# A change to a kernel

A Trainium2 kernel in raw Bass for eight cores. Each change is traced through the code before it is run; then its result is given, and at the end why.

## The inputs

From the reference program:

~~~python
D_MODEL = 1024
BATCH = 8
SEQ = 4096
DEPTH = 1
MEM_LEN = 256
MIX_WIDTH = D_MODEL
A_WIDTH = MIX_WIDTH // 2
B_WIDTH = MIX_WIDTH - A_WIDTH
A_HEADS = 4
A_HEAD_DIM = A_WIDTH // A_HEADS
B_HEADS = 4
CHUNK = 128
CONV_W = 3
IN_A = 2 * A_WIDTH
IN_B = 3 * B_WIDTH
IN_TOTAL = IN_A + IN_B
X_HEADS = 4
X_HEAD_DIM = D_MODEL // X_HEADS
D_FF = ((8 * D_MODEL // 3 + 255) // 256) * 256
EPS = 1e-6
kernel_name = "hybrid_sgu_shortconv_xattn_layer"
def setup_inputs(seed: int = 0) -> dict:
    key = jax.random.key(seed)
    ks = jax.random.split(key, 24)
    f32 = jnp.float32
    nrm = lambda k, shape, scale: jax.random.normal(k, shape, f32) * scale
    gain = lambda k, n: 1.0 + 0.02 * jax.random.normal(k, (n,), f32)
    return {
        "x": jax.random.normal(ks[0], (BATCH, SEQ, D_MODEL), f32),
        "mem": jax.random.normal(ks[1], (BATCH, MEM_LEN, D_MODEL), f32),
        "ln_mix_g": gain(ks[2], D_MODEL),
        "w_in": nrm(ks[3], (D_MODEL, IN_TOTAL), D_MODEL ** -0.5),
        "sgu_ln_g": gain(ks[4], A_WIDTH),
        "sgu_ln_b": nrm(ks[5], (A_WIDTH,), 0.02),
        "w_spatial": nrm(ks[6], (A_HEADS, CHUNK, CHUNK), CHUNK ** -0.5),
        "b_spatial": 1.0 + nrm(ks[7], (A_HEADS, CHUNK), 0.02),
        "conv_w": nrm(ks[8], (CONV_W, B_WIDTH), CONV_W ** -0.5),
        "grp_norm_a": gain(ks[9], A_WIDTH),
        "grp_norm_b": gain(ks[10], B_WIDTH),
        "w_out": nrm(ks[11], (MIX_WIDTH, D_MODEL), MIX_WIDTH ** -0.5),
        "ln_attn_g": gain(ks[12], D_MODEL),
        "ln_mem_g": gain(ks[13], D_MODEL),
        "w_q": nrm(ks[14], (D_MODEL, D_MODEL), D_MODEL ** -0.5),
        "w_kv": nrm(ks[15], (D_MODEL, 2 * D_MODEL), D_MODEL ** -0.5),
        "w_o": nrm(ks[16], (D_MODEL, D_MODEL), D_MODEL ** -0.5),
        "ln_ffn_g": gain(ks[17], D_MODEL),
        "w_gate_up": nrm(ks[18], (D_MODEL, 2 * D_FF), D_MODEL ** -0.5),
        "w_down": nrm(ks[19], (D_FF, D_MODEL), D_FF ** -0.5),
        "ln_final_g": gain(ks[20], D_MODEL),
    }
~~~

## The kernel

This version passes the check below. Parts that the changes do not touch are left out, as marked.

~~~python
import numpy as np
import concourse.bass as bass
import concourse.mybir as mybir
from concourse.bass_utils import run_bass_kernel_spmd
from itertools import count
F32 = mybir.dt.float32
BF16 = mybir.dt.bfloat16
U8 = mybir.dt.uint8
AF = mybir.ActivationFunctionType
ALU = mybir.AluOpType
AX = mybir.AxisListType
D = 1024
# ... lines 13 to 15 left out
MEM = 256
DFF = 2816
KF = DFF // 128
# ... lines 19 to 27 left out
    def wait_ge(self, sem, n):
        if n > self.seen.get(sem.name, 0):
            self.seen[sem.name] = n
            self.e.wait_ge(sem, n)
def build_program():
    nc = bass.Bass("TRN2", target_bir_lowering=False)
    x_d = nc.dram_tensor("x", [128, NS, 8, T], F32, kind="ExternalInput").ap()
    mem_d = nc.dram_tensor("mem", [128, 8, MEM], F32, kind="ExternalInput").ap()
# ... lines 36 to 41 left out
    w_o_d = nc.dram_tensor("w_o", [2, 128, 8, 512], F32, kind="ExternalInput").ap()
# ... lines 43 to 48 left out
    fold_d = nc.dram_tensor("fold", [4, 128, 8, 512], BF16, kind="Internal").ap()
# ... lines 50 to 75 left out
    o_h = alloc(KF * 1024)
# ... lines 77 to 82 left out
    def view(off, dt, *shape):
        n = 1
        for s_ in shape:
            n *= s_
        ap = big[:, off:off + n * (2 if dt == BF16 else 4)].bitcast(dt)
        if len(shape) == 2:
            ap = ap.rearrange("p (a b) -> p a b", a=shape[0])
        elif len(shape) == 3:
            ap = ap.rearrange("p (a b c) -> p a b c", a=shape[0], b=shape[1])
        return ap
# ... lines 93 to 114 left out
    xnA = view(o_xa, BF16, 8, 512)
    xnB = view(o_xb, BF16, 8, 512)
    hb = view(o_h, BF16, KF, 512)
    a = o_scr
    ynb = view(a, BF16, 8, 512)
    vnb = view(a + 8192, BF16, 4, 512)
    ybb = view(a + 12288, F32, 4, 512)
    ub = view(a + 20480, F32, 4, 512)
    vgb = view(a + 28672, F32, 4, 512)
    gcb = view(a + 28672, F32, 2, 512)
    tb = view(a + 32768, F32, 2, 512)
    zb = view(a + 36864, F32, 2, 514)
    pTb = view(a, BF16, 4, 1024)
    pTk = pTb.rearrange("p t (k c) -> p t k c", k=8)
    pb = view(a + 8192, F32, 2, 1024)
# ... lines 130 to 140 stand in the diff
    sq0 = view(a + 32768, BF16, 8, 512)
    hvg = [view(a + 8192 * b, F32, 4, 512) for b in range(2)]
    hub = [view(x2 + 8192 * b, F32, 4, 512) for b in range(2)]
    hyb = [view(a + 16384 + 8192 * b, F32, 4, 512) for b in range(2)]
    hvn = [view(a + 32768 + 4096 * b, BF16, 4, 512) for b in range(2)]
    hyn = [[hvn[b][:, c, :] for c in range(4)] +
           [view(x2 + 4096 * b + 1024 * c, BF16, 512) for c in range(4)] for b in range(2)]
    hp = view(a + 32768, F32, 2, 1024)
    hpn = [view(x2 + 8192 * b, BF16, 4, 1024) for b in range(2)]
# ... lines 150 to 156 stand in the diff
        return ps[:, b * 512:(b + 1) * 512]
    def pair(t):
        b = 4 + 2 * (t % 2)
        return ps[:, b * 512:(b + 2) * 512]
    def sems(names):
        return [nc.alloc_semaphore(n) for n in names.split()]
    (pe_v, pe_u, pe_gc, pe_val, pe_gb, pe_sp, pe_wout, pe_score, pe_tr, pe_vo, pe_gate, pe_up, pe_down, pe_sum,
     pe_E, pe_kv, pe_qk, pe_vof) = sems(
        "pe_v pe_u pe_gc pe_val pe_gb pe_sp pe_wout pe_score pe_tr pe_vo pe_gate pe_up pe_down pe_sum "
        "pe_E pe_kv pe_qk pe_vof")
    (act_sq0, act_r0, act_ln, act_rstd, act_ls, act_gv, act_gu, act_vn, act_gc, act_tap, act_psq, act_p0, act_qsq, act_q0, act_exp, act_tr, act_silu,
     act_kv, act_qk, act_vof, act_gx) = sems(
        "act_sq0 act_r0 act_ln act_rstd act_ls act_gv act_gu act_vn act_gc act_tap act_psq act_p0 act_qsq act_q0 act_exp act_tr act_silu "
        "act_kv act_qk act_vof act_gx")
    (dve_sq0, dve_sx, dve_sf, dve_so, dve_sa, dve_sb, dve_bn, dve_mv, dve_nm, dve_zp, dve_z, dve_t1,
     dve_t2, dve_gb, dve_sm, dve_ga, dve_rw, dve_gx, dve_mx, dve_nb, dve_rc, dve_pn, dve_rv, dve_mul, dve_rd,
     dve_padd, dve_qadd, dve_wt, dve_idb, dve_E, dve_mem, dve_vof) = sems(
        "dve_sq0 dve_sx dve_sf dve_so dve_sa dve_sb dve_bn dve_mv dve_nm dve_zp dve_z dve_t1 "
        "dve_t2 dve_gb dve_sm dve_ga dve_rw dve_gx dve_mx dve_nb dve_rc dve_pn dve_rv dve_mul dve_rd "
        "dve_padd dve_qadd dve_wt dve_idb dve_E dve_mem dve_vof")
# ... lines 177 to 185 left out
    out_fold = sems("out_fold0 out_fold1 out_fold2 out_fold3")
# ... lines 187 to 221 left out
        return 3 + 2 * i if i < NS - 2 else 2 * NS - 2 + (i - NS + 2)
    def p_head(cls, b, c):
        if cls in "ab":
            return 4 * c + 2 * b - 4 + (cls == "a")
        return {"t": 12, "f": 26}[cls] + 7 * b + c - 1
    def p_head_first(cls, b):
        return {"b": 1, "a": 2}[cls] + 2 * b if cls in "ab" else {"t": 5, "f": 7}[cls] + b
    def acc_head(cls, b):
        if b == 0:
            return acc[:, 0 if cls in "at" else 1, :]
        return acc[:, 0, :] if cls == "f" else sg[:, 0 if cls in "at" else 1, :]
    ACB_HEAD = {("a", 0): 0, ("b", 0): 1, ("a", 1): 2, ("b", 1): 3, ("t", 0): 0, ("t", 1): 2, ("f", 0): 1, ("f", 1): 0}
    def in_xn(m):
        return 16 * (m // 3 + (m % 3 == 2))
    def gu_bank(j, hf):
# ... lines 237 to 243 stand in the diff
        @block.tensor
        def _(e):
            pe = Waits(e)
            n_sum = [0]
            def product(out, ws, xk, done, first=None):
                nk = len(ws)
                for k in range(nk):
                    if first is not None:
                        first(k)
                    ins = e.matmul(out, lhsT=ws[k], rhs=xk[k], start=(k == 0), stop=(k == nk - 1))
                ins.then_inc(done, 1)
            def r1(n, k, *shape):
                g = g1(n, k)
                if k >= 8:
                    pe.wait_ge(in_fold[k - 8], 16 * (n - 1))
# ... lines 259 to 273 left out
            def v(n, j):
# ... lines 275 to 279 left out
                product(bank(4 + j), [xnA[:, k, j * 128:(j + 1) * 128] for k in range(8)],
                        [w[:, k, :] for k in range(8)], pe_v)
            def u(n, m):
                w = r1(n, 1, 8, 512)
                pe.wait_ge(act_gv, 4 * n + m + 1)
                product(bank(4 + m), [w[:, k, m * 128:(m + 1) * 128] for k in range(8)], xa, pe_u)
            def gc(n, m):
# ... lines 287 to 289 left out
                elif m == 1:
                    pe.wait_ge(dve_z, 4 * n + 1)
                elif m == 2:
# ... lines 293 to 295 left out
                product(bank((4, 5, 6, 5)[m]), [w[:, k, 0:128] for k in range(8)], xa, pe_gc)
            def val(n, m):
# ... lines 298 to 300 left out
                elif m == 1:
                    pe.wait_ge(dve_gb, 4 * n + 1)
                elif m == 2:
                    pe.wait_ge(dve_gb, 4 * n + 2)
                else:
                    pe.wait_ge(act_gc, 4 * n + 3)
                product(bank((5, 6, 7, 6)[m]), [w[:, k, 128:256] for k in range(8)], xa, pe_val)
            def gb(n, m):
# ... lines 309 to 311 left out
                elif m == 1:
                    pe.wait_ge(dve_sm, 4 * n + 1)
                elif m == 2:
# ... lines 315 to 317 left out
                product(bank((6, 7, 4, 7)[m]), [w[:, k, 256:384] for k in range(8)], xa, pe_gb)
            def sp(n, h):
# ... lines 320 to 322 left out
                elif h == 1:
                    pe.wait_ge(act_gc, 4 * n + 1)
                elif h == 2:
# ... lines 326 to 367 left out
            def wout(n, m):
# ... lines 369 to 371 left out
                elif m % 2:
# ... lines 373 to 378 left out
                mc = (m % 4) * 128
                product(bank(4 + m % 4), [w[:, k, mc:mc + 128] for k in range(8)], [ynb[:, k, :] for k in range(8)],
                        pe_wout, first)
            def score(n, t):
# ... lines 383 to 386 left out
                else:
                    pe.wait_ge(act_exp, 4 * n + t - 1)
# ... lines 389 to 393 left out
                ins.then_inc(pe_score, 1)
# ... lines 395 to 403 left out
            def vo(n, m):
                w = r1(n, 10 + m // 4, 8, 512)
                pe.wait_ge(act_tr, 4 * n + 4)
                if m < 4:
                    pe.wait_ge(act_exp, 4 * n + 4)
                else:
                    pe.wait_ge(dve_rv, 8 * n + m - 3)
                mc = (m % 4) * 128
                product(bank(4 + m % 4), [w[:, k, mc:mc + 128] for k in range(8)], [pTk[:, :, k, :] for k in range(8)],
                        pe_vo)
            def g(i, j):
# ... lines 415 to 419 left out
                for hf, done in ((0, pe_gate), (1, pe_up)):
                    at = 2 * j + hf
                    if j in (9, 10):
                        if i == 0:
                            pe.wait_ge(dve_rv, 16)
                        elif n < NS:
                            pe.wait_ge((dve_gb, act_gc, dve_z, dve_gb)[at - 18], 4 * n + (3 if at == 18 else 4))
                        else:
                            pe.wait_ge(dve_rv, 8 * n)
                    elif at < 3:
                        if i == 0:
                            pe.wait_ge(act_vof, 8)
                            pe.wait_ge(dve_vof, 8)
# ... lines 433 to 437 left out
                    product(bank(gu_bank(j, hf)), [w[:, hf, k, q:q + 128] for k in range(8)], xb, done, scaled)
            def d(i, m):
# ... lines 440 to 443 left out
                product(bank(d_bank(m)), [w[:, k, :] for k in range(KF)], [hb[:, k, :] for k in range(KF)], pe_down,
# ... lines 445 to 463 left out
            def hv(b, j):
                first = None
                if b == 0:
                    pe.wait_ge(dve_sx, 8 * min(j + 1, 3))
                    if j == 0:
                        def first(k):
                            if k == 0:
                                pe.wait_ge(in_wv, 16)
                            elif k == 4:
# ... lines 473 to 480 left out
                product(out, [xn[b][:, k, j * 128:(j + 1) * 128] for k in range(8)], [w[:, k, :] for k in range(8)],
                        pe_v, first)
            def hu(b, m):
# ... lines 484 to 489 left out
                else:
# ... lines 491 to 493 left out
                    else:
                        pe.wait_ge((act_gc, dve_z, dve_gb)[m], 1)
                    out = bank((5, 6, 7, 0)[m])
                product(out, [w[:, k, m * 128:(m + 1) * 128] for k in range(8)], xh[b], pe_u)
            def hgc_(k):
# ... lines 499 to 503 left out
                elif k == 1:
# ... lines 505 to 507 left out
                product(bank(4 if k else 5), [w[:, q, 0:128] for q in range(8)], xh[b], pe_gc)
            def hval(k):
# ... lines 510 to 513 left out
                elif k == 1:
# ... lines 515 to 517 left out
                product(bank(5 if k else 6), [w[:, q, 128:256] for q in range(8)], xh[b], pe_val)
            def hgb(k):
# ... lines 520 to 523 left out
                elif k == 1:
                    pe.wait_ge(act_gu, 6)
                else:
                    pe.wait_ge(dve_gb, k)
                product(bank(6 if k else 7), [w[:, q, 256:384] for q in range(8)], xh[b], pe_gb)
# ... lines 529 to 539 left out
            def hwout(b, m):
# ... lines 541 to 543 left out
                else:
                    pe.wait_ge((act_gc, dve_z, dve_gb, dve_sm)[m], 8)
# ... lines 546 to 550 left out
                mc = (m % 4) * 128
                product(bank(4 + m % 4), [w[:, k, mc:mc + 128] for k in range(8)], hyn[b], pe_wout, first)
            def hscore(b, t):
# ... lines 554 to 557 left out
                else:
                    pe.wait_ge(act_exp, 4 * b + t - 1)
                b2 = pair(t)
                for k in range(8):
                    for hf in range(2):
                        ins = e.matmul(b2[:, hf * 512:(hf + 1) * 512], lhsT=xn[b][:, k, t * 128:(t + 1) * 128],
                                       rhs=qkr[hf][:, k, :], start=(k == 0), stop=(k == 7))
                ins.then_inc(pe_score, 1)
            def htr(b, t):
                pe.wait_ge(dve_pn, 4 * b + t + 1)
                pe.wait_ge(act_tr, 4 * b + t)
                pe.wait_ge(act_ln, n_sum[0])
                pe.wait_ge(dve_idb, 1)
                b3 = bank(3).bitcast(BF16)
                for k in range(8):
# ... lines 573 to 584 stand in the diff
                product(bank(4 + m % 4), [vor[m // 4][:, k, mc:mc + 128] for k in range(8)],
                        [hpk[b][:, :, k, :] for k in range(8)], pe_vo)
            def kv(c):
                w = ring2((0, 1, 4, 5)[c // 4], 8, 512)
                pe.wait_ge(dve_mem, 8)
                if c < 3:
                    pe.wait_ge(act_gv if c else act_gu, 5 + c if c else 8)
                elif c == 8:
                    pe.wait_ge(act_qk, 16)
                elif c % 8 >= 3:
                    pe.wait_ge(act_kv, c - 2)
                mc = (c % 4) * 128
                product(bank(c % 8 % 3)[:, 0:MEM], [w[:, k, mc:mc + 128] for k in range(8)],
                        [memn[:, k, :] for k in range(8)], pe_kv)
            def qk(f):
                half, fc = divmod(f, 8)
                w = ring2(2 + half, 4, 1024)
                pe.wait_ge(act_kv, 8)
                pe.wait_ge(act_qk, f - 2)
                b = bank(f % 3)
                for hh in range(2):
                    for kk in range(2):
                        ins = e.matmul(b[:, hh * 256:(hh + 1) * 256],
                                       lhsT=w[:, hh * 2 + kk, fc * 128:(fc + 1) * 128],
                                       rhs=KVT[:, half * 4 + hh * 2 + kk, :], start=(kk == 0), stop=(kk == 1))
                ins.then_inc(pe_qk, 1)
            def vof(f):
                half, hm = divmod(f, 8)
# ... lines 613 to 623 stand in the diff
                for _ in range(n):
                    e.matmul(bank(0)[:, 0:128], lhsT=ones, rhs=ones, start=True, stop=True)
            def warm(out, freed, at, n):
                pe.wait_ge(freed, at)
                pe.wait_ge(dve_wt, 1)
                for _ in range(n):
                    e.matmul(out, lhsT=ones, rhs=wTm.rearrange("p a b -> p (a b)"), start=True, stop=True)
            def rw_sums():
                pe.wait_ge(dve_wt, 1)
                pe.wait_ge(act_ln, 1)
                for h in range(4):
                    ins = e.matmul(bank(3)[:, h * 128:(h + 1) * 128], lhsT=ones, rhs=wTm[:, h, :], start=True,
                                   stop=True)
                ins.then_inc(pe_E, 1)
            pe.wait_ge(pool_ones, 1)
# ... lines 639 to 656 left out
            for k in range(8):
                if k:
                    hgc_(k)
                    if k == 2:
# ... lines 661 to 663 left out
                        e.matmul(bank(3)[:, 0:MEM], lhsT=ones, rhs=acb[:, 2, 0:MEM], start=True,
# ... lines 665 to 669 left out
                if k == 3:
                    warm(bank(3), act_ln, n_sum[0], 6)
                if 3 <= k < 7:
                    kv(2 * k - 6)
                    kv(2 * k - 5)
            sum_head("a", 0, 10)
            for f in range(3):
                qk(f)
            warm(bank(4), act_gc, 8, 7)
            for f in range(3, 6):
                qk(f)
            sum_head("b", 0, 10)
            for f in range(6, 10):
                qk(f)
            sum_head("a", 1, 12)
            for f in range(10, 13):
                qk(f)
            sum_head("b", 1, 12)
            for f in range(13, 16):
                qk(f)
            for m in range(8):
# ... lines 691 to 732 stand in the diff
            sum_head("f", 0, 33)
            for m in range(1, 8):
                hvo(1, m)
            for i in range(NS):
                n = i + 1
                if i == 0:
                    for j in range(8):
                        g(0, j)
                    sum_head("f", 1, 40)
                    g(0, 8)
                    sum_x(2)
                    for j in range(9, 22):
                        g(0, j)
                    for m in range(8):
                        d(0, m)
# ... lines 748 to 770 left out
                sp(n, 0)
                sp(n, 1)
# ... lines 773 to 777 left out
                sp(n, 2)
                sp(n, 3)
# ... lines 780 to 832 left out
        def _(e):
# ... lines 834 to 875 left out
                    square(acc[:, 2, 0:cols], src, act_q0)
                else:
                    k += c - 1
                    act.wait_ge(dve_qadd, k - 1)
                    square(sqq[:, k % 2, 0:cols], src, act_qsq)
            def gv(n, j):
                act.wait_ge(pe_v, 4 * n + j + 1)
                act.wait_ge(dve_z if j < 2 else dve_ga, 4 * n)
                e.activation(out=vgb[:, j, :], in_=bank(4 + j), func=AF.Gelu_apprx_tanh).then_inc(act_gv, 1)
            def gu(n, m):
                act.wait_ge(pe_u, 4 * n + m + 1)
                act.wait_ge(dve_sa, 4 * n)
                act.wait_ge(pe_tr, 4 * n)
                e.activation(out=ub[:, m, :], in_=bank(4 + m), func=AF.Gelu_apprx_tanh).then_inc(act_gu, 1)
            def vn(n, j):
# ... lines 891 to 898 stand in the diff
            def gc(n, m):
                act.wait_ge(pe_gc, 4 * n + m + 1)
                act.wait_ge(dve_z, 4 * n + m - 1)
                if m == 0:
                    act.wait_ge(act_vn, 4 * n + 4)
                e.copy(out=gcb[:, m % 2, :], in_=bank((4, 5, 6, 5)[m])).then_inc(act_gc, 1)
            def tap0(n, m):
                act.wait_ge(dve_z, 4 * n + m + 1)
                act.wait_ge(dve_sb, 4 * n)
                e.activation(out=ybb[:, m, :], in_=zb[:, m % 2, 0:512], func=AF.Copy,
                             scale=cvec[:, C_CW + m:C_CW + m + 1]).then_inc(act_tap, 1)
            def sqb(n, m):
                act.wait_ge(dve_gb, 4 * n + m + 1)
                p_square("b", n, m, ybb[:, m, :])
            def sqa(n, h):
                act.wait_ge(dve_ga, 4 * n + h + 1)
# ... lines 915 to 931 left out
            def exps(n, t):
# ... lines 933 to 938 left out
                ins.then_inc(act_exp, 1)
            def trc(n, t):
                act.wait_ge(pe_tr, 4 * n + t + 1)
                act.wait_ge(pe_vo, 8 * n)
                e.copy(out=pTb[:, t, :], in_=bank(3).bitcast(BF16)).then_inc(act_tr, 1)
# ... lines 944 to 947 left out
            def p_square_head(cls, b, c, src):
                if c == 0:
                    if cls == "t":
                        act.wait_ge(dve_padd, 10 + 2 * b)
                    elif cls == "f":
# ... lines 953 to 970 left out
            def hgcopy(k):
                act.wait_ge(pe_gc, k + 1)
                act.wait_ge(dve_z, k - 1)
                e.copy(out=hgc[:, k % 2, :], in_=bank(4 if k else 5)).then_inc(act_gc, 1)
            def htap0(k):
                m, b = divmod(k, 2)
                act.wait_ge(dve_z, k + 1)
                e.activation(out=hyb[b][:, m, :], in_=hzb[:, k % 2, 0:512], func=AF.Copy,
                             scale=cvec[:, C_CW + m:C_CW + m + 1]).then_inc(act_tap, 1)
            def hsqb(k):
                m, b = divmod(k, 2)
                act.wait_ge(dve_gb, k + 1)
                p_square_head("b", b, m, hyb[b][:, m, :])
            def hsqa(k):
                m, b = divmod(k, 2)
                act.wait_ge(dve_ga, k + 1)
# ... lines 987 to 997 left out
            def hexps(b, t):
# ... lines 999 to 1003 left out
                                       in_=pair(t)[:, h * 256:(h + 1) * 256], func=AF.Exp, bias=nbs[:, s, h:h + 1],
                                       scale=rst[:, b, t:t + 1], accum_out=den[:, t % 2, h:h + 1])
                ins.then_inc(act_exp, 1)
            def htrc(b, t):
                act.wait_ge(pe_tr, 4 * b + t + 1)
                e.copy(out=hpT[b][:, t, :], in_=bank(3).bitcast(BF16)).then_inc(act_tr, 1)
            def kv(c):
                act.wait_ge(pe_kv, c + 1)
                if c == 8:
                    act.wait_ge(pe_qk, 16)
                e.mul(out=KVT[:, c % 8, :], in_=bank(c % 8 % 3)[:, 0:MEM],
                      mul=0.0625 if c < 8 else 1.0).then_inc(act_kv, 1)
            def qk(f):
                act.wait_ge(pe_qk, f + 1)
                act.wait_ge(act_vn, 8)
# ... lines 1019 to 1027 stand in the diff
            for j in range(4):
                hgv(0, j)
            for m in range(4):
                hgu(0, m)
                sqx_head(1, 2 * m)
            rstd(1, D)
            ln(0)
            hgcopy(0)
            htap0(0)
            for j in range(4):
                hvnorm(0, j)
            hsqb(0)
            for j in range(4):
                hgv(1, j)
            hgu(1, 0)
            act.wait_ge(in_mem, 16)
            q_square("mem", 0, 0, memT[:, 0, :], MEM)
            q_square("mem", 0, 1, memT[:, 1, :], MEM)
            for m in range(1, 4):
                hgu(1, m)
                q_square("mem", 0, 2 * m, memT[:, 2 * m, :], MEM)
                q_square("mem", 0, 2 * m + 1, memT[:, 2 * m + 1, :], MEM)
# ... lines 1050 to 1054 left out
            rstd(2, D, 0, MEM)
            hsqa(0)
            for k in range(2, 7):
# ... lines 1058 to 1061 left out
                if 4 <= k < 7:
                    kv(2 * k - 8)
                    kv(2 * k - 7)
            kv(6)
            kv(7)
# ... lines 1067 to 1075 left out
            for f in range(2, 6):
                qk(f)
            rstd(1, 512)
            for f in range(6, 10):
                qk(f)
            rstd(2, 512)
            for f in range(10, 13):
                qk(f)
            act.wait_ge(dve_sa, 4)
            rstd(0, 512)
            for f in range(13, 16):
                qk(f)
            for m in range(8):
                hsqt(0, m)
                hgx(0, m)
# ... lines 1091 to 1128 stand in the diff
            hsqf(1, 0)
            rstd(1, D)
            for m in range(1, 8):
                hsqf(1, m)
            for i in range(NS):
                n = i + 1
                if i == 0:
                    for j in range(8):
                        silu(0, j)
                        sqx(2, j)
                    act.wait_ge(dve_sf, 8)
                    rstd(1, D)
                    rstd(0, D)
                    silu(0, 8)
                    for j in range(9, 22):
                        silu(0, j)
# ... lines 1145 to 1236 left out
        def _(e):
# ... lines 1238 to 1241 left out
            def p_add(cls, n, c):
# ... lines 1243 to 1247 left out
                elif (cls, c) in (("a", 2), ("b", 2)):
# ... lines 1249 to 1268 left out
            def scale_f(n, k, c):
                if n == 0:
                    dve.wait_ge(pe_score, 8)
# ... lines 1272 to 1277 left out
            def scale_x(m, k, c):
                dve.wait_ge(pe_score, 4 * m)
# ... lines 1280 to 1290 left out
            def scales_a(n, k):
                dve.wait_ge(pe_vo, 8 * n)
                for c in range(4):
                    dve.wait_ge(dve_ga, 4 * n + c + 1)
                    scaled(ynb[:, c, :], ub[:, c, :], C_GA + c, 0, k, dve_sa)
            def scales_b(n, k):
                dve.wait_ge(pe_vo, 8 * n)
                for c in range(4):
                    dve.wait_ge(dve_gb, 4 * n + c + 1)
# ... lines 1300 to 1311 left out
            def z(n, m):
                zt = zb[:, m % 2, :]
                dve.wait_ge(act_tap, 4 * n + m - 1)
# ... lines 1315 to 1319 left out
            def taps(n, m):
# ... lines 1321 to 1326 left out
                dve.wait_ge(act_tap, k)
                for jj, done in ((1, dve_t1), (2, dve_t2)):
# ... lines 1329 to 1333 left out
            def gb(n, m):
                dve.wait_ge(pe_gb, 4 * n + m + 1)
                dve.wait_ge(dve_t2, 4 * n + m + 1)
                tt(ybb[:, m, :], bank((6, 7, 4, 7)[m]), ybb[:, m, :], ALU.mult, dve_gb)
            def spg(n, h):
                k = 4 * n + h + 1
                dve.wait_ge(pe_sp, k)
                dve.wait_ge(dve_ga, k - 2)
# ... lines 1342 to 1349 left out
                tt(ub[:, h, :], t, ub[:, h, :], ALU.mult, dve_ga)
# ... lines 1351 to 1359 left out
            def mx(n, t):
                k = 4 * n + t + 1
                dve.wait_ge(pe_score, k)
# ... lines 1363 to 1368 left out
            def pn(n, t):
                k = 4 * n + t + 1
                q = 4 * (n % 2) + t
                src = (hp if n < 2 else pb)[:, t % 2, :]
                dst = (hpn[n] if n < 2 else pnb)[:, t, :]
                dve.wait_ge(act_exp, k)
                e.reciprocal(out=rdn[:, q, :], in_=den[:, t % 2, :]).then_inc(dve_rc, 1)
                dve.wait_ge(dve_rc, k)
                e.tensor_tensor(out=dst.rearrange("p (h m) -> p h m", h=4), in0=src.rearrange("p (h m) -> p h m", h=4),
                                in1=rdn[:, q, :].unsqueeze(2).to_broadcast([128, 4, 256]),
                                op=ALU.mult).then_inc(dve_pn, 1)
            def rv(n, m):
                dve.wait_ge(pe_vo, 8 * n + m + 1)
                xm = xs[:, n % 3, m, :]
                tt(xm, bank(4 + m % 4), xm, ALU.add, dve_rv)
            def mul(i, j):
# ... lines 1385 to 1390 stand in the diff
                xm = xs[:, i % 3, m, :]
                tt(xm, bank(d_bank(m)), xm, ALU.add, dve_rd)
            def p_add_head(cls, b, c):
                k = p_head(cls, b, c)
                dve.wait_ge(act_psq, k + 1)
                if c == 1:
                    dve.wait_ge(act_p0, p_head_first(cls, b))
                else:
                    dve.wait_ge(dve_padd, p_head(cls, b, c - 1) + 1)
                src = acc_head(cls, b)
                last = 3 if cls in "ab" else 7
                tt(acb[:, ACB_HEAD[cls, b], :] if c == last else src, src, sqp[:, k % 2, :], ALU.add, dve_padd)
            def sqx_head(b):
                for c in range(1, 8, 2):
                    dve.wait_ge(in_xq[b][c // 2], 16)
# ... lines 1406 to 1417 left out
            def hz(k):
                m, b = divmod(k, 2)
                zt = hzb[:, k % 2, :]
                dve.wait_ge(act_tap, k - 1)
                if b:
                    dve.wait_ge(dve_zp, 2 * k)
                elif k == 0:
# ... lines 1425 to 1428 left out
                tt(zt[:, 2:514], bank(5 if k else 6), hgc[:, k % 2, :], ALU.mult, dve_z)
            def htaps(k):
                m, b = divmod(k, 2)
                zt = hzb[:, k % 2, :]
# ... lines 1433 to 1436 left out
                dve.wait_ge(act_tap, k + 1)
                for jj, done in ((1, dve_t1), (2, dve_t2)):
# ... lines 1439 to 1443 left out
            def hgb(k):
                m, b = divmod(k, 2)
                dve.wait_ge(pe_gb, k + 1)
                dve.wait_ge(dve_t2, k + 1)
                tt(hyb[b][:, m, :], bank(6 if k else 7), hyb[b][:, m, :], ALU.mult, dve_gb)
            def hspg(k):
                h, b = divmod(k, 2)
                dve.wait_ge(pe_sp, k + 1)
                dve.wait_ge(dve_ga, k - 1)
                dve.wait_ge(dve_E, 4)
                t = htb[:, k % 2, :]
# ... lines 1455 to 1458 left out
                dve.wait_ge(dve_sm, k + 1)
                dve.wait_ge(act_gu, 4 * b + h + 1)
                tt(hub[b][:, h, :], t, hub[b][:, h, :], ALU.mult, dve_ga)
            def hscales_a(b, k):
                s = 0 if b == 0 else 2
                dve.wait_ge(pe_sp, 7 + b)
                for c in range(4):
                    scaled(hyn[b][c], hub[b][:, c, :], C_GA + c, s, k, dve_sa)
            def hscales_b(b, c, k):
                s = 1 if b == 0 else 0
                dve.wait_ge(dve_sa, 4)
                scaled(hyn[b][4 + c], hyb[b][:, c, :], C_GB + c, s, k, dve_sb)
            def hrw(b, m):
                dve.wait_ge(pe_wout, 8 * b + m + 1)
                xm = xs[:, b, m, :]
# ... lines 1474 to 1482 stand in the diff
            dve.wait_ge(pool_id, 1)
            e.tensor_copy(out=idb, in_=ident).then_inc(dve_idb, 1)
            dve.wait_ge(pool_wt, 4)
            e.tensor_copy(out=wTm, in_=wTf).then_inc(dve_wt, 1)
            for j in range(4):
                st(0, j)
            dve.wait_ge(pe_E, 1)
            dve.wait_ge(in_bsp, 16)
            for h in range(4):
                e.scalar_tensor_tensor(out=E[:, h, :], in0=bank(3)[:, h * 128:(h + 1) * 128],
                                       scalar=cvec[:, C_BLN + h:C_BLN + h + 1], in1=bspb[:, h, :], op0=ALU.mult,
                                       op1=ALU.add).then_inc(dve_E, 1)
            sqx_head(1)
            scales_x_head(1, rstd())
            ln(0)
# ... lines 1498 to 1502 left out
            for c in range(1, 8):
                q_add("mem", 0, c, MEM)
            ln(1)
            k_mem = rstd()
            for k in range(8):
# ... lines 1508 to 1518 left out
                if k == 2:
                    for c in range(8):
                        scaled(memn[:, c, :], memT[:, c, :], C_MEM + c, 2, k_mem, dve_mem, MEM)
# ... lines 1522 to 1526 left out
                hscales_b(0, c, k)
            hscales_a(1, rstd())
            k = rstd()
            for m in range(8):
                hrw(0, m)
                if m < 4:
                    hscales_b(1, m, k)
                if m > 1:
                    p_add_head("t", 0, m - 1)
            for m in range(8):
                hrw(1, m)
                if m == 0:
                    p_add_head("t", 0, 7)
                elif m > 1:
                    p_add_head("t", 1, m - 1)
            p_add_head("t", 1, 7)
# ... lines 1543 to 1567 stand in the diff
                    p_add_head("f", 0, m - 1)
            p_add_head("f", 0, 7)
            rv(1, 0)
            k = rstd()
            rv(1, 1)
            for m in range(2, 8):
                if m < 4:
                    scale_f(0, k, 2 * m - 4)
                    scale_f(0, k, 2 * m - 3)
                else:
                    scale_f(0, k, m)
                rv(1, m)
                p_add_head("f", 1, m - 1)
            p_add_head("f", 1, 7)
            for i in range(NS):
                n = i + 1
# ... lines 1584 to 1726 left out
        def _(e):
# ... lines 1728 to 1730 left out
            def load2(i, k):
                q = g2(i, k)
                if k < 11:
                    e.dma_start(out=slot2(q, 2, 8, 256), in_=w_gu_d[k]).then_inc(in_r2[q % 3], 16)
                else:
                    e.dma_start(out=slot2(q, KF, 128), in_=w_dn_d[k - 11]).then_inc(in_r2[q % 3], 16)
# ... lines 1737 to 1747 left out
            def once(g, src, *shape):
                e.dma_start(out=slot2(g, *shape), in_=src).then_inc(in_r2[g % 3], 16)
# ... lines 1750 to 1766 left out
            once(0, w_k_d[0], 8, 512)
            pool.wait_ge(pe_v, 8)
            load_cv(0, 1)
            once(1, w_k_d[1], 8, 512)
            pool.wait_ge(pe_u, 8)
            load_cv(0, 2)
            pool.wait_ge(dve_mem, 8)
            once(2, w_qT_d[0], 4, 1024)
            pool.wait_ge(pe_gb, 2)
            load_cv(0, 3)
            pool.wait_ge(pe_kv, 4)
            once(3, w_qT_d[1], 4, 1024)
            pool.wait_ge(pe_gb, 4)
            load_wo(0, 0)
            pool.wait_ge(pe_gb, 6)
            load_wo(0, 1)
            pool.wait_ge(pe_kv, 8)
            once(4, w_v_d[0], 8, 512)
            pool.wait_ge(pe_qk, 8)
# ... lines 1786 to 1801 stand in the diff
            load2(0, 2)
            for k in range(6, 9):
                pool.wait_ge(pe_up, 2 * k - 10)
                load2(0, k)
            pool.wait_ge(pe_up, 8)
            load_vu(2, 0)
            pool.wait_ge(pe_up, 10)
            load_vu(2, 1)
            pool.wait_ge(pe_up, 12)
            load_cv(2, 0)
            for k in range(9, 14):
                pool.wait_ge(pe_up, 2 * k - 4)
                load2(0, k)
            for k in range(14, 19):
                pool.wait_ge(pe_down, k - 13)
                load2(0, k)
            for k in range(3):
                pool.wait_ge(pe_down, 6 + k)
                load2(1, k)
            for i in range(1, NS):
                n = i + 1
                mix = n < NS
                if not mix:
                    for k in range(6, 19):
# ... lines 1826 to 1831 left out
                        else:
                            load2(i, k)
# ... lines 1834 to 1840 left out
                load2(i, 3)
# ... lines 1842 to 1845 left out
                load2(i, 4)
# ... lines 1847 to 1850 left out
                load2(i, 5)
# ... lines 1852 to 1854 left out
                for k in range(6, 14):
                    pool.wait_ge(pe_up, 22 * i + 2 * k - 4)
                    load2(i, k)
                for k in range(14, 17):
                    pool.wait_ge(pe_down, 8 * i + k - 13)
                    load2(i, k)
                pool.wait_ge(pe_score, 4 * n + 4)
# ... lines 1862 to 1865 left out
                for k in range(17, 19):
                    pool.wait_ge(pe_down, 8 * i + k - 13)
                    load2(i, k)
                pool.wait_ge(pe_vo, 8 * n + 4)
                if n + 1 < NS:
                    load_vu(n + 1, 1)
                    pool.wait_ge(pe_down, 8 * i + 6)
                    load2(i + 1, 0)
                    pool.wait_ge(pe_vo, 8 * n + 8)
                    load_cv(n + 1, 0)
                    for k in range(1, 3):
                        pool.wait_ge(pe_down, 8 * i + 6 + k)
                        load2(i + 1, k)
                else:
# ... lines 1880 to 1882 left out
                    for k in range(3, 6):
                        pool.wait_ge(pe_down, 8 * i + 3 + k)
                        load2(n, k)
        @block.sync
        def _(e):
            sp = Waits(e)
            def x_load(m):
                e.dma_start(out=xs[:, m % 3], in_=x_d[:, m]).then_inc(in_x[m % 3], 16)
            def fold_load(n, k):
                q = g1(n, 8 + k)
                sp.wait_ge(out_fold[k], 16)
                e.dma_start(out=slot1(q, 8, 512), in_=fold_d[k]).then_inc(in_fold[k], 16)
            e.dma_start(out=cvec, in_=cvec_d).then_inc(in_cvec, 16)
            for b in range(2):
                for q in range(4):
                    e.dma_start(out=xs[:, b, 2 * q:2 * q + 2, :],
                                in_=x_d[:, b, 2 * q:2 * q + 2, :]).then_inc(in_xq[b][q], 16)
                if b == 0:
                    e.dma_start(out=wTf, in_=wspT_d).then_inc(in_wsp, 16)
                    e.dma_start(out=bspb, in_=bspb_d).then_inc(in_bsp, 16)
                    sp.wait_ge(in_wv, 16)
            e.dma_start(out=memT, in_=mem_d).then_inc(in_mem, 16)
            sp.wait_ge(act_qk, 8)
# ... lines 1906 to 1917 stand in the diff
                e.dma_start(out=y_d[:, i - 1], in_=xs[:, (i - 1) % 3]).then_inc(out_y[(i - 1) % 3], 16)
                if n == NS:
                    break
                sp.wait_ge(pe_gb, 4 * n + 4)
                fold_load(n, 0)
                sp.wait_ge(pe_wout, 8 * n + 4)
                fold_load(n, 1)
                if i + 2 < NS:
                    sp.wait_ge(out_y[(i - 1) % 3], 16 * ((i - 1) // 3 + 1))
                    x_load(i + 2)
                sp.wait_ge(pe_wout, 8 * n + 8)
                fold_load(n, 2)
                sp.wait_ge(pe_score, 4 * n + 4)
                fold_load(n, 3)
            for c in range(4):
                sp.wait_ge(dve_so, 8 * NS - 6 + 2 * c)
                e.dma_start(out=y_d[:, NS - 1, 2 * c:2 * c + 2, :],
                            in_=xs[:, (NS - 1) % 3, 2 * c:2 * c + 2, :]).then_inc(out_yl[c], 16)
            for b in range(3):
                sp.wait_ge(out_y[b], 16 * len(range(b, NS - 1, 3)))
            for c in range(4):
                sp.wait_ge(out_yl[c], 16)
    return nc
def _host_layout(inputs):
# ... lines 1942 to 1972 left out
    for b in range(8):
        d = dict(shared)
        d["x"] = f(x[b].reshape(NS, T, 8, 128).transpose(3, 0, 2, 1))
        d["mem"] = f(mem[b].reshape(MEM, 8, 128).transpose(2, 1, 0))
# ... lines 1977 to 1985 left out
~~~

## The check

Each version is built for the chip and then run in the instruction-level simulator with its race detector on. The run must end, and the outputs must be finite and agree with the reference within bounds. A version can fail by a data race, a semaphore race, a deadlock, NaN or inf, wrong values, a read of memory that it has not written, or a refusal by the build. The simulator fills memory that was never written with NaN and refuses most reads of bytes that still belong to an earlier tile.

## Change 1, to the kernel above

~~~diff
--- before.py
+++ after.py
@@ -130,11 +130,11 @@
     pnb = view(a + 16384, BF16, 4, 1024)
     x2 = o_x + 2 * 16384
     memT = view(o_r2 + 2 * SLOT, F32, 8, MEM)
-    memn = view(o_h, BF16, 8, MEM)
-    KVT = view(o_h + 4096, BF16, 8, MEM)
-    hgc = view(o_h + 8192, F32, 2, 512)
-    htb = view(o_h + 12288, F32, 2, 512)
-    hzb = view(o_h + 16384, F32, 2, 514)
+    hgc = view(o_h, F32, 2, 512)
+    htb = view(o_h + 4096, F32, 2, 512)
+    hzb = view(o_h + 8192, F32, 2, 514)
+    memn = view(o_h + 14336, BF16, 8, MEM)
+    KVT = view(o_h + 18432, BF16, 8, MEM)
     ident = view(a + 24576, F32, 128)
     wTf = view(a + 25088, F32, 4, 128)
     bspb = view(a + 27136, F32, 4, 128)
@@ -150,7 +150,7 @@
     hpT = [view(a + 16384 + 8192 * b, BF16, 4, 1024) for b in range(2)]
     hpk = [t.rearrange("p t (k c) -> p t k c", k=8) for t in hpT]
     qkr = [view(a + k * 8192, BF16, 8, 512) for k in range(2)]
-    vor = qkr
+    vor = [view(o_h + k * 8192, BF16, 8, 512) for k in range(2)]
     xn = [xnA, xnB]
     ps = nc.alloc_psum_tensor("ps", [128, 4096], F32)
     def bank(b):
@@ -237,7 +237,6 @@
         if j in (9, 10):
             return 4 + 2 * (j - 9) + hf
         return (2 * j + hf - (4 if j > 10 else 0)) % 3
-    VOF_BANK = (0, 1, 2, 4, 5)
     def d_bank(m):
         return (40 + m) % 3
     with nc.Block() as block:
@@ -573,12 +572,11 @@
                     ins = e.transpose(b3[:, k * 128:(k + 1) * 128], hpn[b][:, t, k * 128:(k + 1) * 128], idb)
                 ins.then_inc(pe_tr, 1)
             def hvo(b, m):
-                pe.wait_ge(act_vof, 8)
-                pe.wait_ge(dve_vof, 8)
+                pe.wait_ge(act_vof, 4 * (m // 4) + 4)
+                pe.wait_ge(dve_vof, 4 * (m // 4) + 4)
                 pe.wait_ge(act_tr, 4 * b + 4)
                 if b == 0 and m < 4:
-                    pe.wait_ge(act_exp, 8)
-                    pe.wait_ge(dve_vof, 8)
+                    pe.wait_ge(act_exp, 7 + m // 2)
                 else:
                     pe.wait_ge(dve_rv, 8 * b + m - 3)
                 mc = (m % 4) * 128
@@ -613,11 +611,9 @@
                 h, mc = hm // 2, hm % 2
                 w = ring2(6 + half, 8, 512)
                 pe.wait_ge(act_kv, 16)
-                if f >= 5:
-                    pe.wait_ge(act_vof if f % 2 else dve_vof, (f - 5) // 2 + 1)
-                elif f >= 3:
-                    pe.wait_ge(act_exp, 7)
-                product(bank(VOF_BANK[f % 5]), [KVT[:, h * 2 + kk, mc * 128:(mc + 1) * 128] for kk in range(2)],
+                if f >= 3:
+                    pe.wait_ge(dve_vof if f % 2 == 0 else act_vof, (f - 3) // 2 + 1)
+                product(bank(f % 3), [KVT[:, h * 2 + kk, mc * 128:(mc + 1) * 128] for kk in range(2)],
                         [w[:, h * 2 + kk, :] for kk in range(2)], pe_vof)
             def warm_first(n):
                 pe.wait_ge(pool_ones, 1)
@@ -691,42 +687,50 @@
                 hwout(0, m)
             for m in range(4):
                 hwout(1, m)
+                kv(8 + m)
             pe.wait_ge(dve_padd, 19)
             sum_tokens(ACB_HEAD["t", 0])
             for m in range(4, 8):
                 hwout(1, m)
-            kv(8)
+                kv(8 + m)
             hscore(0, 0)
-            kv(9)
+            vof(0)
             hscore(0, 1)
-            kv(10)
+            vof(1)
             pe.wait_ge(dve_padd, 26)
             sum_tokens(ACB_HEAD["t", 1])
             hscore(0, 2)
             htr(0, 0)
-            kv(11)
+            vof(2)
+            vof(3)
             hscore(0, 3)
             htr(0, 1)
-            kv(12)
+            vof(4)
+            vof(5)
             hscore(1, 0)
             htr(0, 2)
-            kv(13)
+            vof(6)
+            vof(7)
             hscore(1, 1)
             htr(0, 3)
-            kv(14)
+            vof(8)
+            vof(9)
             hscore(1, 2)
             htr(1, 0)
-            kv(15)
+            vof(10)
+            vof(11)
             hscore(1, 3)
             htr(1, 1)
-            for f in range(8):
-                vof(f)
+            vof(12)
+            vof(13)
+            hvo(0, 0)
             htr(1, 2)
-            for f in range(8, 16):
-                vof(f)
+            hvo(0, 1)
+            vof(14)
+            vof(15)
+            hvo(0, 2)
             htr(1, 3)
-            warm(bank(6), act_exp, 8, 6)
-            for m in range(8):
+            for m in range(3, 8):
                 hvo(0, m)
             hvo(1, 0)
             pe.wait_ge(act_tr, 8)
@@ -891,8 +895,8 @@
                 act.wait_ge(dve_nm, n + 1)
                 act.wait_ge(pe_sp, 4 * n)
                 if n == 2:
-                    act.wait_ge(out_fold[2], 16)
-                    act.wait_ge(out_fold[3], 16)
+                    act.wait_ge(out_fold[0], 16)
+                    act.wait_ge(out_fold[1], 16)
                 act.wait_ge(dve_pn, 4 * n)
                 e.activation(out=vnb[:, j, :], in_=vgb[:, j, :], func=AF.Identity,
                              bias=nmr[:, n % 2, j:j + 1], scale=sdv[:, n % 2, j:j + 1]).then_inc(act_vn, 1)
@@ -1019,9 +1023,11 @@
                 e.copy(out=qkr[f // 8][:, f % 8, :], in_=bank(f % 3)).then_inc(act_qk, 1)
             def vof(f):
                 act.wait_ge(pe_vof, f + 1)
-                act.wait_ge(pe_score, 8)
-                act.wait_ge(out_fold[f // 8], 16)
-                e.copy(out=vor[f // 8][:, f % 8, :], in_=bank(VOF_BANK[f % 5])).then_inc(act_vof, 1)
+                act.wait_ge(dve_t2, 8)
+                act.wait_ge(dve_ga, 8)
+                if f >= 14:
+                    act.wait_ge(pe_kv, 16)
+                e.copy(out=vor[f // 8][:, f % 8, :], in_=bank(f % 3)).then_inc(act_vof, 1)
             for c in range(0, 8, 2):
                 sqx_head(0, c)
             rstd_first()
@@ -1091,38 +1097,36 @@
             for m in range(4):
                 hsqt(1, m)
                 hgx(1, m)
+                kv(8 + m)
             rstd(0, D, 0, 4, rst[:, 0, :])
             for m in range(4, 8):
                 hsqt(1, m)
                 hgx(1, m)
-            kv(8)
-            kv(9)
+                kv(8 + m)
             hexps(0, 0)
-            kv(10)
+            vof(0)
             hexps(0, 1)
             rstd(0, D, 0, 4, rst[:, 1, :])
             hexps(0, 2)
             htrc(0, 0)
-            kv(11)
+            vof(2)
             hexps(0, 3)
             htrc(0, 1)
-            kv(12)
+            vof(4)
             hexps(1, 0)
             htrc(0, 2)
-            kv(13)
+            vof(6)
             hexps(1, 1)
             htrc(0, 3)
-            kv(14)
+            vof(8)
             hexps(1, 2)
             htrc(1, 0)
-            kv(15)
+            vof(10)
+            htrc(1, 1)
             hexps(1, 3)
-            htrc(1, 1)
-            for f in range(0, 8, 2):
-                vof(f)
+            vof(12)
             htrc(1, 2)
-            for f in range(8, 16, 2):
-                vof(f)
+            vof(14)
             htrc(1, 3)
             for m in range(8):
                 hsqf(0, m)
@@ -1385,6 +1389,9 @@
                 dve.wait_ge(pe_up, 22 * i + j + 1)
                 dve.wait_ge(act_silu, 22 * i + j + 1)
                 dve.wait_ge(pe_down, 8 * i)
+                if i == 0 and j == 0:
+                    dve.wait_ge(out_fold[2], 16)
+                    dve.wait_ge(out_fold[3], 16)
                 tt(hb[:, j, :], bank(gu_bank(j, 1)), sg[:, j % 2, :], ALU.mult, dve_mul)
             def rd(i, m):
                 dve.wait_ge(pe_down, 8 * i + m + 1)
@@ -1474,9 +1481,12 @@
                 tt(xm, bank(4 + m % 4), xm, ALU.add, dve_rw)
             def vof(f):
                 dve.wait_ge(pe_vof, f + 1)
-                dve.wait_ge(pe_score, 8)
-                dve.wait_ge(out_fold[f // 8], 16)
-                e.tensor_copy(out=vor[f // 8][:, f % 8, :], in_=bank(VOF_BANK[f % 5])).then_inc(dve_vof, 1)
+                dve.wait_ge(dve_gb, 8)
+                dve.wait_ge(dve_ga, 8)
+                dve.wait_ge(act_tap, 8)
+                if f >= 14:
+                    dve.wait_ge(pe_kv, 16)
+                e.tensor_copy(out=vor[f // 8][:, f % 8, :], in_=bank(f % 3)).then_inc(dve_vof, 1)
             dve.wait_ge(in_cvec, 16)
             sqx_head(0)
             scales_x_head(0, rstd())
@@ -1543,25 +1553,29 @@
             rt()
             mx(0, 0)
             mx(0, 1)
+            vof(1)
             pn(0, 0)
             mx(0, 2)
+            vof(3)
             pn(0, 1)
             mx(0, 3)
+            vof(5)
             pn(0, 2)
             rt()
             mx(1, 0)
+            vof(7)
             pn(0, 3)
             mx(1, 1)
+            vof(9)
             pn(1, 0)
             mx(1, 2)
+            vof(11)
             pn(1, 1)
             mx(1, 3)
+            vof(13)
             pn(1, 2)
-            for f in range(1, 8, 2):
-                vof(f)
             pn(1, 3)
-            for f in range(9, 16, 2):
-                vof(f)
+            vof(15)
             for m in range(8):
                 rv(0, m)
                 if m > 1:
@@ -1786,16 +1800,16 @@
             once(5, w_v_d[1], 8, 512)
             pool.wait_ge(pe_qk, 16)
             once(6, w_o_d[0], 8, 512)
+            pool.wait_ge(pe_kv, 12)
+            once(7, w_o_d[1], 8, 512)
+            pool.wait_ge(pe_kv, 16)
+            load2(0, 0)
             pool.wait_ge(pe_gb, 8)
             lend(0, 3)
             pool.wait_ge(pe_wout, 12)
             lend(0, 4)
             pool.wait_ge(pe_wout, 16)
             lend(0, 5)
-            pool.wait_ge(pe_kv, 12)
-            once(7, w_o_d[1], 8, 512)
-            pool.wait_ge(pe_kv, 16)
-            load2(0, 0)
             pool.wait_ge(pe_vof, 8)
             load2(0, 1)
             pool.wait_ge(pe_vof, 16)
@@ -1906,12 +1920,14 @@
             e.dma_start(out=fold_d[0], in_=qkr[0]).then_inc(out_fold[0], 16)
             sp.wait_ge(act_qk, 16)
             e.dma_start(out=fold_d[1], in_=qkr[1]).then_inc(out_fold[1], 16)
+            sp.wait_ge(act_vof, 4)
+            sp.wait_ge(dve_vof, 4)
+            e.dma_start(out=fold_d[2], in_=vor[0]).then_inc(out_fold[2], 16)
+            sp.wait_ge(act_vof, 8)
+            sp.wait_ge(dve_vof, 8)
+            e.dma_start(out=fold_d[3], in_=vor[1]).then_inc(out_fold[3], 16)
             sp.wait_ge(pe_tr, 8)
             x_load(2)
-            for k in range(2):
-                sp.wait_ge(act_vof, 4 * k + 4)
-                sp.wait_ge(dve_vof, 4 * k + 4)
-                e.dma_start(out=fold_d[2 + k], in_=vor[k]).then_inc(out_fold[2 + k], 16)
             for i in range(1, NS):
                 n = i + 1
                 sp.wait_ge(dve_so, 8 * i)
~~~

### Trace

1. The diff in order.
 - Views in `o_h` are re-laid (hgc, htb, hzb, memn, KVT), and `vor` moves from `qkr` to `o_h`.
 - `VOF_BANK` goes; vof uses bank `f % 3`.
 - `hvo` waits per half of `vor` and per `act_exp`.
 - PE `vof` gets new waits; the PE schedule puts kv(8..15) among hwout(1,m) and vof among hscore, htr and hvo; a warm is dropped.
 - ACT `vn` at n == 2 waits on out_fold[0], [1].
 - ACT and DVE `vof` get new waits and new places.
 - `mul(0,0)` waits on out_fold[2], [3].
 - The pool queue moves once(7) and load2(0,0) ahead of the lends.
 - SP stores fold 2 and 3 before `x_load(2)`.

2. Layout in bytes from `o_h`: hgc 0–4096, htb 4096–8192, hzb 8192–12304 (2·514·4), memn 14336–18432, KVT 18432–22528. `o_h` is KF·1024 = 22528, so it fits exactly. `vor[0]` is 0–8192 and `vor[1]` 8192–16384. vof(f) writes 1024 bytes at 1024·f: f 0–3 over hgc, 4–7 over htb, 8–12 over hzb, 14 and 15 over memn chunks 0–3. KVT, which is still being read, is not touched.

3. Can a vof copy land on a live head buffer? On ACT, `dve_t2, 8` follows the last taps, which read hzb and themselves wait `act_tap` 8; ACT's last htap0 waited `dve_z` 8, when hgc had been read. `dve_ga, 8` ends hspg's use of htb. DVE waits `dve_gb` 8 (after t2 8), `dve_ga` 8 and `act_tap` 8, covering ACT's reads of hzb. For f ≥ 14 both wait `pe_kv` 16, the last read of memn. The saving of the conv halo is in omitted lines; the printed `dve_zp` waits show it on its own semaphore, and it is left open here.

4. PE bank reuse in vof. Bank f%3 was last held by vof(f−3). f = 3 waits act_vof 1 (vof 0 is ACT's); f = 4 waits dve_vof 1 (vof 1); f = 14 waits dve_vof 11//2+1 = 6 (vof 11); f = 15 waits act_vof 7 (vof 12). All match. vof 0–2 follow kv(13..15) in banks 2, 0, 1, and `act_kv, 16` says those were copied out.

5. kv(8..15) earlier. kv(8) waits `act_qk` 16, which frees banks 0–2 for c = 8, 9, 10; kv(11) waits act_kv 9. ACT's kv(8) waits `pe_qk` 16 before overwriting K in KVT. Could PE stall? kv(11) needs ACT kv(8), behind hsqt(1,0) and hgx(1,0), which need hwout(1,0), already issued. The `dve_padd` 19 wait needs the t0 squares only, ahead of that on ACT. kv(15) needs act_kv 13, so ACT kv(12), behind rstd, whose sum PE issues before hwout(1,4). No cycle.

6. First trips of the interleave. PE: score00, vof0, score01, vof1, sum, score02, htr00, vof2, vof3. DVE: mx00, mx01, vof1, pn00, mx02, vof3. htr00 waits pn 1, which follows DVE vof1, whose product is already issued, and act_exp 1. It also waits act_ln, which ACT reaches after hexps(0,1), needing only score01 and mx01. vof3 waits act_vof 1, on ACT right after hexps(0,0). All reachable.

7. A middle trip. score10, htr02, vof6, vof7: htr02 needs pn(0,2), which follows DVE vof5; the PE issued vof5 after htr01. htr02 also needs act_tr 2 (htrc01, before ACT vof4). vof6 needs dve_vof 2 (vof3); vof7 needs act_vof 3 (vof4). The probability ring is partly in omitted lines; taking hexps(1,1) to need pn(0,3), that sits behind DVE vof7, needing htr02 and ACT vof4, both earlier than hexps(1,1). hexps(1,3) needing pn(1,1) behind vof11 needs htr10 (act_tr 4) and ACT vof8, again earlier on ACT.

8. The end. ACT: htrc10, vof10, htrc11, hexps13, vof12, htrc12, vof14, htrc13. PE: score13, htr11, vof12, vof13, hvo00, htr12, hvo01, vof14, vof15, hvo02, htr13. hvo00 writes bank 4, last held by score(1,2) in banks 4–5, so act_exp 7 is right; hvo01 in bank 5 gets 7 too; hvo02 and hvo03 in banks 6, 7 get 8. vof13 wants act_vof 6 (vof10), and ACT reaches it after htrc10. htr12 wants pn 7 (after DVE vof13) and act_tr 6. vof15 wants act_vof 7 (vof12) behind hexps13, whose score precedes. htr13 wants pn 8, which DVE now issues before vof15. DVE vof15 finds its product, then rv(0,0) frees hvo(0,4). No cycle.

9. Does hvo read half-written weights? m < 4 reads vor[0]: four ACT and four DVE copies (f 0–7), counts 4 and 4. m ≥ 4 requires 8 and 8. The b = 0, m = 0 wait of act_tr 4 covers hpT[0].

10. qkr is no longer overwritten by vof, so who overwrites it while fold 0 and 1 are being stored? In region `a`, vnb (a+8192) and ybb (a+12288) lie on qkr[1], ynb on qkr[0]. ACT vn(2) waits out_fold[0], [1]; tap0 follows through dve_z and act_gc behind act_vn; ynb follows dve_ga behind sp. vgb, gcb, tb and zb lie above a+28672. Covered.

11. hb over vor: mul(0,0) waits out_fold[2], [3] before DVE's first write, and later j follow on that queue. hvo's reads precede g on the PE, where the Trainium skill states matmuls complete in program order, and mul waits `pe_up`. g's banks 0–2 keep waiting act_vof 8 and dve_vof 8.

12. Pool: once(7) reuses slot 1 after g = 4's kv 8–11 (pe_kv 12); load2(0,0), slot 2, after g = 5 (pe_kv 16); load2(0,1), slot 0, after vof 8. pe_kv 16 needs no lend, as gate weights are read only later. The body of lend is left out.

13. SP: fold 2 and 3 wait for 4+4 and 8+8 copies, none needing `x_load(2)`, which still waits pe_tr 8 for hpn. The Trainium skill asks for the full count of 16 per DMA semaphore, and each out_fold has its own.

14. No fault followed to a failure. The riskiest new access is vof 14 and 15 on memn, and vof 8–12 on hzb, closed by `pe_kv, 16`, `dve_t2, 8` and `act_tap, 8`; the interleave was found free of a cycle. The forecast is a pass, with the omitted halo, lend and hexps lines as what remains uncertain.

Verdict before the run: it passes the check (chance of passing: 85 in 100).

### Result

The version passed the check. It also gave the right result on a Trainium2 chip.

## Why change 1 passed

A near version failed with a data race:

~~~text
PsumBankConflict: PSUM bank conflict (core 0): PE WRITE(ps) and the earlier Activation READ(ps) both use PSUM bank 0, partitions 0-31, and nothing orders them: the earlier instruction is Activation instruction #157 and engine PE is only synchronized with Activation instructions through #151.
Prior Instruction I-9485 : ACT Activation out=[dt.bfloat16@big_set+60480:[[106176, 128], [1, 256]]] in=[dt.float32@ps_set:[[4096, 128], [1, 256]], 0, 1, 0] func=ActivationFunctionType.Identity  update:S[act_kv]++1
[cut]
~~~

From that version to this one:

~~~diff
--- before.py
+++ after.py
@@ -611,5 +611,5 @@
                 h, mc = hm // 2, hm % 2
                 w = ring2(6 + half, 8, 512)
-                pe.wait_ge(act_kv, 12 + 4 * half)
+                pe.wait_ge(act_kv, 16)
                 if f >= 3:
                     pe.wait_ge(dve_vof if f % 2 == 0 else act_vof, (f - 3) // 2 + 1)
~~~

The near version broke at the bank handover from the second K/V pass to the new vof products. `kv(c)` uses bank `c % 8 % 3`, so kv(13), kv(14) and kv(15) are the last in banks 2, 0 and 1. `product(bank(f % 3), ...)` then puts vof(0), vof(1) and vof(2) into banks 0, 1 and 2, and `pe.wait_ge(act_kv, 16)` is the one wait that `vof` itself prints for them: none of these three waits on a vof count. The waits of `hscore(0, 0)`, which PE runs before vof(0), are partly left out, but the message shows that they did not order this pair.

The near version had `12 + 4 * half`, so vof(0) waited for 12. PE had already waited for 13 through `pe.wait_ge(act_kv, c - 2)` at kv(15), while kv(14)'s copy is the fifteenth count. The message fits: a PE write against an Activation read of bank 0 with `S[act_kv]++1`, the pair likely being vof(0) and kv(14)'s copy. Each m of 4 to 7 issues hsqt, hgx and kv on ACT. If these are one instruction each, #151 is kv(12), the thirteenth count, and #157 is kv(14).

The rule is the message's and the Trainium skill's on PSUM: two engines on one bank and quadrant must be ordered. Waiting for 16 covers all three banks as well as the V rows in KVT. From f = 3 on, the alternating dve_vof and act_vof waits free each bank.

The trace in hindsight. Step 4 decided it: it names kv(13..15) in banks 2, 0, 1 and gives `act_kv, 16` as the closing wait, which is the line the near version weakened. Recounting the vof waits gives dve_vof 6 at f = 14 and act_vof 7 at f = 15, as written. No step's conclusion proved false. Step 5 is too narrow in saying that the `dve_padd` 19 wait needs the t0 squares only: DVE runs `hrw(1, 0)` before `p_add_head("t", 0, 7)`, so the count also needs hwout(1, 0), which PE issues before that wait. Step 3 left the conv halo open, step 7 assumed the probability ring's waits, and step 12 relied on the unseen slot index of `load2` and body of `lend`; the passing run settles these for the checker, and the right result on the chip agrees. The last step names the memn and hzb overwrites as riskiest; no run shows what happens without those waits.

To carry over. When a new product takes over PSUM banks that another loop rotated through, list the last user of each bank and check that the wait count reaches every one of those copies, not only the data the product reads.
